# A change to a kernel

A Trainium2 kernel in Tile. Each change is traced through the code before it is run; then its result is given, and at the end why.

## The inputs

From the reference program:

~~~python
D_MODEL = 1024
BATCH = 1
SEQ = 256
DEPTH = 1
D_MIX = D_MODEL
RET_HEADS = 4
RET_DK = 128
RET_DV = 128
RET_CHUNK = 128
NSA_HEADS = 8
NSA_KV_GROUPS = 2
NSA_HPG = NSA_HEADS // NSA_KV_GROUPS
NSA_DH = 64
CMP_LEN = 32
CMP_STRIDE = 16
CMP_HID = 256
SEL_BLOCK = 64
SEL_TOPN = 16
WINDOW = 512
Q_BLOCK = 128
FORCED_SCORE = 1e9
ROPE_THETA = 10000.0
PEER_HEADS = 8
PEER_NKEYS = 128
PEER_EXPERTS = PEER_NKEYS * PEER_NKEYS
PEER_TOPK = 16
PEER_DQ = 256
PEER_DHALF = PEER_DQ // 2
PEER_TOK_BLOCK = 128
NORM_EPS = 1e-6
KV_COLS = NSA_KV_GROUPS * NSA_DH
IN_SPLITS = (RET_HEADS * RET_DK, RET_HEADS * RET_DK, RET_HEADS * RET_DV, RET_HEADS * RET_DV,
             NSA_HEADS * NSA_DH, KV_COLS, KV_COLS, KV_COLS, KV_COLS, KV_COLS, KV_COLS,
             NSA_HEADS * 3)
IN_COLS = sum(IN_SPLITS)
kernel_name = "hymba_retention_nsa_peer_block"
_drawn_inputs = setup_inputs
def setup_inputs(seed: int = 0) -> dict:
    key = jax.random.key(seed)
    ks = jax.random.split(key, 24)
    L = DEPTH
    def nrm(k, shape, s):
        return jax.random.normal(k, shape, jnp.float32) * s
    return {
        "x": nrm(ks[0], (BATCH, SEQ, D_MODEL), 1.0),
        "c": nrm(ks[1], (BATCH, D_MODEL), 1.0),
        "w_ada": nrm(ks[2], (L, D_MODEL, 6 * D_MODEL), 0.5 * D_MODEL ** -0.5),
        "b_ada": nrm(ks[3], (L, 6 * D_MODEL), 0.02),
        "g_norm_mix": 1.0 + nrm(ks[4], (L, D_MODEL), 0.02),
        "w_in": nrm(ks[5], (L, D_MODEL, IN_COLS), D_MODEL ** -0.5),
        "pe_cmp_k": nrm(ks[6], (L, CMP_LEN, NSA_DH), 0.1),
        "pe_cmp_v": nrm(ks[7], (L, CMP_LEN, NSA_DH), 0.1),
        "w_cmp_k1": nrm(ks[8], (L, CMP_LEN * NSA_DH, CMP_HID), (CMP_LEN * NSA_DH) ** -0.5),
        "b_cmp_k1": nrm(ks[9], (L, CMP_HID), 0.02),
        "w_cmp_k2": nrm(ks[10], (L, CMP_HID, NSA_DH), CMP_HID ** -0.5),
        "w_cmp_v1": nrm(ks[11], (L, CMP_LEN * NSA_DH, CMP_HID), (CMP_LEN * NSA_DH) ** -0.5),
        "b_cmp_v1": nrm(ks[12], (L, CMP_HID), 0.02),
        "w_cmp_v2": nrm(ks[13], (L, CMP_HID, NSA_DH), CMP_HID ** -0.5),
        "w_out": nrm(ks[14], (L, D_MIX, D_MODEL), D_MIX ** -0.5),
        "g_norm_ffn": 1.0 + nrm(ks[15], (L, D_MODEL), 0.02),
        "w_peer_q": nrm(ks[16], (L, D_MODEL, PEER_HEADS * PEER_DQ), D_MODEL ** -0.5),
        "peer_subkeys": nrm(ks[17], (L, PEER_HEADS, 2, PEER_NKEYS, PEER_DHALF), PEER_DHALF ** -0.5),
        "peer_down": nrm(ks[18], (L, PEER_EXPERTS, D_MODEL), D_MODEL ** -0.5),
        "peer_up": nrm(ks[19], (L, PEER_EXPERTS, D_MODEL), PEER_HEADS ** -0.5),
        "g_norm_final": 1.0 + nrm(ks[20], (D_MODEL,), 0.02),
    }
def setup_inputs(seed=0):
    import zlib
    import numpy as np
    out = dict(_drawn_inputs(seed))
    spreads = {}
    factors = {'b_ada': 3.115,
     'g_norm_mix': 7.646,
     'pe_cmp_k': 8.0,
     'pe_cmp_v': 7.506,
     'w_cmp_k1': 3.452,
     'b_cmp_k1': 8.0,
     'w_cmp_k2': 3.434,
     'b_cmp_v1': 40.92,
     'g_norm_ffn': 6.632,
     'g_norm_final': 8.257}
    for name, (base, spread) in spreads.items():
        noise = np.random.default_rng([zlib.crc32(name.encode()), seed]).standard_normal(out[name].shape)
        drawn = base * np.exp(spread * noise) if base else spread * noise
        out[name] = __import__('jax').numpy.asarray(drawn.astype(out[name].dtype))
    for name, factor in factors.items():
        out[name] = (out[name] * factor).astype(out[name].dtype)
    return out
~~~

## The kernel

This version passes the check below. Parts that the changes do not touch are left out, as marked.

~~~python
import math
from contextlib import ExitStack
import numpy as np
import concourse.bass as bass
import concourse.tile as tile
from concourse import mybir
from concourse.masks import make_identity
import concourse._compat as _compat
def _warn_once_fixed(msg, *args, **kwargs):
    pass
_compat.warn_once_per_call_stack = _warn_once_fixed
_compat.log.warn_once_per_call_stack = _warn_once_fixed
try:
    bass.log.warn_once_per_call_stack = _warn_once_fixed
except Exception:
    pass
F32 = mybir.dt.float32
F32R = mybir.dt.float32r
BF = mybir.dt.bfloat16
F16 = mybir.dt.float16
I32 = mybir.dt.int32
U32 = mybir.dt.uint32
AF = mybir.ActivationFunctionType
ALU = mybir.AluOpType
AX = mybir.AxisListType
PSUM = bass.MemoryType.PSUM
DRAM = bass.MemoryType.DRAM
P = 128
T = 256
D = 1024
KC = D // P
EPS = 1e-6
NEG = -1e30
TINY = float(np.finfo(np.float32).tiny)
NT = 128
WSC = 32768.0
RAW = 3
HB = 4
LB = 4
PRAW = 3
CQ = 1.7
CD = 1.15
GATE = 28
EARLY = 5
NF1 = 3
NF2 = 1
FAFTER = False
SPL = 1
CT = 1.1
AFTER = ("top",)
NCAND = 50
CAND = [(0, 0, 1, 16), (16, 1, 2, 8), (24, 2, 3, 5), (29, 3, 4, 4), (33, 4, 5, 3), (36, 5, 8, 2), (42, 8, 16, 1)]
def build(tc, I, out, dbg=None, stop=None):
    nc = tc.nc
    dbg = dbg or {}
    es = ExitStack()
    order = {"on": set()}
    class Ordered:
        def __init__(self, eng, name):
            self.eng, self.name = eng, name
        def __getattr__(self, name):
            fn = getattr(self.eng, name)
            def call(*a, **kw):
                i = fn(*a, **kw)
                if self.name in order["on"]:
                    tc.stamp_issue_order_token(i.ins, "start")
                return i
            return call
    V, S, G, PE = Ordered(nc.vector, "V"), Ordered(nc.scalar, "S"), nc.gpsimd, Ordered(nc.tensor, "PE")
    Q = Ordered(nc.sync, "Q")
    uid = [0]
    def mk(pool, shape, dt, tag, bufs=None):
        uid[0] += 1
        kw = {} if bufs is None else {"bufs": bufs}
        return pool.tile(list(shape), dt, tag=tag, name=f"{tag}_{uid[0]}", **kw)
    def dump(name, ap):
        if name in dbg:
            nc.gpsimd.dma_start(dbg[name], ap)
    def f(t):
        return t.bitcast(F32)
    pers = es.enter_context(tc.tile_pool(name="pers", bufs=1))
    stream = es.enter_context(tc.tile_pool(name="stream", bufs=3))
    psp = {}
    NB = {"S": 2, "T": 2, "C": 2, "O": 2, "acc": 4, "dn": 2, "w": 2}
    def psum_pool(name):
        if "es" in psp:
            psp["es"].close()
        psp["es"] = ExitStack()
        psp["p"] = psp["es"].enter_context(tc.tile_pool(name=name, bufs=1, space=PSUM, reuse_waits="tile"))
    psum_pool("ps1")
    dpool = es.enter_context(tc.tile_pool(name="dpool", bufs=1, space=DRAM))
    def bank(tag):
        return mk(psp["p"], (P, 512), F32, tag, bufs=NB[tag])
    ident = mk(pers, (P, P), F32, "ident")
    make_identity(nc, ident)
    x2d = mk(dpool, (P, 2, D), F32, "x2d")
    ga2d = mk(dpool, (1, D), F32, "ga2d")
    csd = mk(dpool, (1, D), F32, "csd")
    raws, splits, last = {}, {}, {}
    def load(key, src, shape=(P, D)):
        tag, bufs = {"A": ("rawA", 2), "B": ("rawB", 2), "wk": ("praw", PRAW), "wv": ("praw", PRAW)}.get(key[0], ("raw", RAW))
        r = mk(stream, (P, D), F32, tag, bufs=bufs)
        n = int(np.prod(shape[1:]))
        v = r[:, :n]
        if len(shape) == 3:
            v = v.rearrange("p (a b) -> p a b", a=shape[1])
        last["load"] = Q.dma_start(v, src)
        raws[key] = (r, n)
    def split(key, n=None):
        r, n = raws.pop(key)
        h = mk(stream, (P, D), F32R, "H", bufs=HB)
        l = mk(stream, (P, D), F32R, "L", bufs=LB)
        S.activation(h[:, :n], r[:, :n], AF.Copy)
        last["L"] = V.tensor_tensor(l[:, :n], r[:, :n], f(h[:, :n]), op=ALU.subtract)
        splits[key] = (h, l)
    def mm(o, a, b, start, stop):
        PE.matmul(o, a, b, start=start, stop=stop)
    def mm3(o, aH, aL, bH, bL, start, stop):
        PE.matmul(o, aH, bH, start=start, stop=False)
        PE.matmul(o, aH, bL, start=False, stop=False)
        PE.matmul(o, aL, bH, start=False, stop=stop)
    def rstd_of(pool, ss, n, inv, tag):
        v = mk(pool, (P, n), F32, tag + "v")
        V.tensor_scalar(v, ss, inv, EPS, op0=ALU.mult, op1=ALU.add)
# ... lines 125 to 129 left out
        V.tensor_tensor(t, y, y, op=ALU.mult)
        V.tensor_tensor(t, t, v, op=ALU.mult)
        V.tensor_scalar(t, t, -0.5, 1.5, op0=ALU.mult, op1=ALU.add)
        V.tensor_tensor(y, y, t, op=ALU.mult)
        return y
    def rstd_pair(pool, sa, sb, tag, between=lambda: None):
        u = mk(pool, (P, 1), F32, tag + "v")
        if sb is None:
            V.tensor_scalar(u, sa, D * EPS, None, op0=ALU.add)
        else:
            V.scalar_tensor_tensor(u, sa, sb, epsd, op0=ALU.add, op1=ALU.add)
        s = mk(pool, (P, 1), F32, tag + "s")
        S.activation(s, u, AF.Sqrt, scale=1.0 / D)
# ... lines 143 to 146 left out
        V.scalar_tensor_tensor(t, y, u, y, op0=ALU.mult, op1=ALU.mult)
# ... lines 148 to 150 left out
    pp = pre.enter_context(tc.tile_pool(name="pp", bufs=1))
    early = ExitStack()
    pe_ = early.enter_context(tc.tile_pool(name="pe", bufs=1))
    wk = early.enter_context(tc.tile_pool(name="wk", bufs=2))
# ... lines 155 to 158 left out
    def table(func, dep=None):
        t = mk(pers, (P, 1), F32, "tinyo", bufs=2)
        S.activation(t, tiny if dep is None else dep, func, scale=0.0)
    order["on"] = {"V", "S", "PE", "Q"}
    table(AF.Tanh)
# ... lines 164 to 169 left out
    for tt in range(2):
        Q.dma_start(xn[:, tt, :], I["x"][tt * P:(tt + 1) * P, :])
    adar = {}
    def load_ada(j):
        r = mk(pp, (P, D), F32, "adaraw", bufs=4)
        Q.dma_start(r, I["wadaT"][j])
        adar[j] = r
    load_ada(KC)
    load_ada(0)
    def row_bcast(dst, src, c0, tag="S", copy=lambda o, i: S.activation(o, i, AF.Copy)):
        for hf in range(2):
            b = bank(tag)
            for q in range(4):
                j = c0 + hf * 4 + q
                mm(b[:, q * P:(q + 1) * P], src[:, j:j + 1].to_broadcast([P, P]), ident, True, True)
            copy(dst[:, hf * 512:(hf + 1) * 512], b)
    cs = mk(pp, (P, D), F32, "cs")
    th = mk(pp, (P, KC), F32, "th")
    S.activation(th, ccol, AF.Tanh, scale=0.5)
    V.scalar_tensor_tensor(th, th, 1.0, ccol, op0=ALU.add, op1=ALU.mult)
# ... lines 190 to 192 left out
    late_copy = []
    row_bcast(cs, th, 0, "O", lambda o, i: late_copy.append((o, i)))
    V.tensor_copy(*late_copy[0])
    acc = mk(pers, (P, 48), F32, "acc")
    mod = mk(pers, (P, 48), F32, "mod")
    mcol = mk(pp, (P, 2, KC), F32, "mcol")
    def ada(j):
        if j not in adar:
            load_ada(j)
        w = adar.pop(j)
        V.scalar_tensor_tensor(w, w, 0.5, cs, op0=ALU.mult, op1=ALU.mult, accum_out=acc[:, j:j + 1])
    def ada_mod(a, b):
        V.tensor_tensor(mod[:, a:b], acc[:, a:b], badaT[:, a:b], op=ALU.add)
    def ada_m(n, a, b):
        s0 = (1 if n == 0 else 4) * KC
        V.scalar_tensor_tensor(mcol[:, n, a:b], mod[:, s0 + a:s0 + b], 1.0, gcols[:, n, a:b], op0=ALU.add, op1=ALU.mult)
    rest = [2 * KC + k for k in range(KC)] + [4 * KC + k for k in range(KC)] + [3 * KC + k for k in range(KC)]
    def filler(n=1):
        for _ in range(n):
            if rest:
                with (tc.issue_after(last["L"].ins) if FAFTER else ExitStack()):
                    ada(rest.pop(0))
    ss = mk(pp, (P, 2), F32, "ss")
    xT = mk(pe_, (P, KC, T), F32, "xT")
    for tt in range(2):
        xq = mk(stream, (P, D), F32, "praw", bufs=PRAW)
# ... lines 219 to 228 left out
    V.tensor_tensor(t1, r1, r1, op=ALU.mult)
    V.scalar_tensor_tensor(t1, t1, -0.5, v1, op0=ALU.mult, op1=ALU.mult)
    V.scalar_tensor_tensor(r1, t1, 1.5, r1, op0=ALU.add, op1=ALU.mult)
    dg1 = []
    for tt in range(2):
        dg = mk(pe_, (P, P), F32, f"dg1{tt}")
        V.tensor_scalar(dg, ident, r1[:, tt:tt + 1], None, op0=ALU.mult)
        dg1.append(dg)
    table(AF.Tanh, s1[:, 0:1])
    def x_product(i):
        b = bank("OC"[i // 2]).rearrange("p (a b) -> p a b", a=2)
        for kk in range(2):
            k = 2 * i + kk
            for tt in range(2):
                mm(b[:, kk, tt * P:(tt + 1) * P], xn[:, tt, k * P:(k + 1) * P], dg1[tt], True, True)
        return b
    def x_copy(i, b):
        S.activation(xT[:, 2 * i:2 * i + 2, :], b, AF.Copy)
# ... lines 247 to 252 left out
    NCB = 792
    def load_k(k):
        for j in (KC + k, k):
            if j not in adar:
                load_ada(j)
        load(("A", k), I["win_A"][k])
        load(("B", k), I["win_B"][k], (P, NCB))
    def m_col(k):
        V.tensor_scalar(mcol[:, 0, k:k + 1], acc[:, KC + k:KC + k + 1], gcols[:, 0, k:k + 1], gb[:, k:k + 1],
                        op0=ALU.mult, op1=ALU.add)
    highs = {}
    def a_high(k):
        r, _ = raws.pop(("A", k))
        h = mk(stream, (P, D), F32R, "H", bufs=HB)
        S.activation(h, r, AF.Copy)
        highs[k] = (r, h)
# ... lines 269 to 300 left out
        V.tensor_tensor(aL, ra, f(aH), op=ALU.subtract)
# ... lines 302 to 331 left out
    G.affine_select(negv, negv, pattern=[[0, 4], [-1, P]], compare_op=ALU.is_ge, fill=NEG, base=0,
                    channel_multiplier=1)
    G.tensor_copy(negm, negv)
    def rope(dst, src, tab, tt, nh, dh, v=0):
        ro = mk(wk, (P, 2, 512), F32, "sq", bufs=2)
        t1, t2 = ro[:, 0, :], ro[:, 1, :]
# ... lines 338 to 352 left out
    def c_split(c, i):
        if ("C", c, i) not in raws:
            load(("C", c, i), I["win_C"][c, i])
        split(("C", c, i))
# ... lines 357 to 371 left out
    def rope_r(src, tt):
        rn = mk(wk, (P, 512), F32, "rn", bufs=3)
        rope(rn, src, ropeR, tt, 4, 128)
        return rn
    def rope_rT(dst, rn, tt):
        b = bank("T")
        for q in range(4):
            PE.transpose(b[:, q * P:(q + 1) * P], rn[:, q * P:(q + 1) * P], ident)
        S.activation(dst[:, :, tt * P:(tt + 1) * P], b.rearrange("p (a b) -> p a b", a=4), AF.Copy)
    def kn_rope(tt):
        rope(kn[:, tt, :], pk[tt][:, :384], ropeN, tt, 6, 64)
        S.activation(vcn[:, tt, :], pk[tt][:, 384:], AF.Copy)
# ... lines 384 to 387 left out
    for tt in range(2):
# ... lines 389 to 434 left out
    for tt in range(2):
# ... lines 436 to 446 left out
    for tt in range(2):
# ... lines 448 to 453 left out
    def compress(kv):
        pe_t, b1_t, w2_t = cmpc[kv]
        b = bank("O")
        for tt in range(2):
# ... lines 458 to 463 left out
        for s in range(2):
            rows = slice(s * 64, (s + 1) * 64)
            bv = b[rows, :].rearrange("p (g t) -> p g t", g=2)
            for g in range(2):
                src = bv[:, g, s:s + 1]
                src = bass.AP(tensor=src.tensor, offset=src.offset, ap=[list(src.ap[0]), [2, 16], [16, 15]])
                V.tensor_tensor(blk[rows, :, g, :], src, pe_t[rows, :, None].to_broadcast([64, 16, 15]), op=ALU.add)
        b = bank("O")
        for i in range(4):
            key = ("w" + kv, i)
            load(key, I["w" + kv + "1"][:, i * 4:i * 4 + 4, :], (P, 4, 256))
            r, _ = raws.pop(key)
            for q in range(4):
                mm(b[:30, :256], blk[:, i * 4 + q].rearrange("p a b -> p (a b)"), r[:, q * 256:(q + 1) * 256],
# ... lines 478 to 488 left out
        V.tensor_tensor(w, u, u, op=ALU.mult)
        V.tensor_scalar(w, w, 0.044715, 1.0, op0=ALU.mult, op1=ALU.add)
        V.tensor_tensor(w, w, u, op=ALU.mult)
        S.activation(w, w, AF.Tanh, scale=math.sqrt(2.0 / math.pi))
        V.tensor_scalar(w, w, 1.0, 0.5, op0=ALU.add, op1=ALU.mult)
        V.tensor_tensor(hid, w, u, op=ALU.mult)
        b = bank("O")
        if kv == "k":
# ... lines 497 to 499 left out
            for g in range(2):
                rows = slice(g * 64, (g + 1) * 64)
                S.activation(kcT[rows, g, :15], b[rows, :15], AF.Copy)
        else:
            vc = mk(wk, (16, P), F32, "vc", bufs=1)
            for g in range(2):
# ... lines 506 to 513 left out
    compress("v")
    dump("kcT", kcT)
    dump("vblk", vblk)
    mixNH = mk(pp, (P, 4, T), F32R, "mixNH")
    mixNL = mk(pp, (P, 4, T), F32R, "mixNL")
    mixRH = mk(pp, (P, 4, T), F32R, "mixRH")
    mixRL = mk(pp, (P, 4, T), F32R, "mixRL")
    def cmp_softmax(tt):
# ... lines 522 to 526 left out
        V.tensor_tensor(s, b[:, :P].rearrange("p (h c) -> p h c", h=8),
                        cmask[:, tt, 0:1, :].to_broadcast([P, 8, 16]), op=ALU.add)
        m = mk(wk, (P, 8), F32, "cs_m")
        V.tensor_reduce(m, s, axis=AX.X, op=ALU.max)
        V.tensor_tensor(s, s, m[:, :, None].to_broadcast([P, 8, 16]), op=ALU.subtract)
        S.activation(s, s, AF.Exp)
        V.tensor_tensor(s, s, cmask[:, tt, 1:2, :].to_broadcast([P, 8, 16]), op=ALU.mult)
        V.tensor_reduce(m, s, axis=AX.X, op=ALU.add)
        V.tensor_scalar(m, m, TINY, None, op0=ALU.max)
        V.reciprocal(m, m)
        V.tensor_tensor(m, m, gate[:, tt, :, 0], op=ALU.mult)
        pc = mk(wk, (P, 8, 32), F32, "cs_p", bufs=1)
        G.memset(pc, 0.0)
        V.tensor_tensor(pc[:, :, :16], s, m[:, :, None].to_broadcast([P, 8, 16]), op=ALU.mult)
        b = bank("T")
        for g in range(2):
# ... lines 543 to 546 left out
    def attn_unit(tt, p):
        res = []
        heads = (0, 1)
        mx = mk(wk, (P, 4), F32, "a_mx", bufs=3)
        sm = mk(wk, (P, 4), F32, "a_sm", bufs=3)
# ... lines 552 to 554 left out
        if tt == 0:
# ... lines 556 to 558 left out
            mm(b, identb, negm.rearrange("p a b -> p (a b)"), False, True)
            V.tensor_reduce(mx, b.rearrange("p (a b) -> p a b", a=4), axis=AX.X, op=ALU.max, negate=True)
            bs = [b, b]
        else:
            for g in heads:
                b = bank("S")
                o = b.rearrange("p (a b) -> p a b", a=2)
                mm(b, qT[:, p, tq], keys[:, g].rearrange("p a b -> p (a b)"), True, False)
                mm(o[:, :, P:], identb, negm[:, :2, :], False, True)
                V.tensor_reduce(mx[:, g * 2:(g + 1) * 2], o, axis=AX.X, op=ALU.max, negate=True)
                bs.append(b)
        w = P * (tt + 1)
        for g in heads:
            pr = mk(wk, (P, 2, T), F32, "a_pr", bufs=7)
            for br in range(2):
                src = bs[g][:, g * 256 + br * P:g * 256 + br * P + P] if tt == 0 else bs[g][:, br * T:(br + 1) * T]
                S.activation(pr[:, br, :w], src, AF.Exp, bias=mx[:, g * 2 + br:g * 2 + br + 1],
                             accum_out=sm[:, g * 2 + br:g * 2 + br + 1])
            prs.append(pr)
        V.reciprocal(sm, sm)
        V.tensor_tensor(sm.rearrange("p (g b) -> p g b", g=2), sm.rearrange("p (g b) -> p g b", g=2),
                        gate[:, tt, p::4, 1:3], op=ALU.mult)
        for g in heads:
            for br in range(2):
                S.activation(prs[g][:, br, :w], prs[g][:, br, :w], AF.Copy,
# ... lines 584 to 591 left out
            S.activation(pT[:, :n, :], b[:, :n * P].rearrange("p (a b) -> p a b", a=n), AF.Copy)
            res.append(pT)
        return res
    def attn_pv(tt, p, res, pcT, ob):
        n = 2 * (tt + 1)
        for i in range(n + 1):
            for g in range(2):
                o = ob[g * 64:(g + 1) * 64, p * P:(p + 1) * P]
                if i < n:
                    br, m = i // (tt + 1), i % (tt + 1)
                    mm(o, vs[:, m, br * P + g * 64:br * P + (g + 1) * 64], res[g][:, i, :], i == 0, False)
                else:
                    mm(o, vblk[:, p, g * 64:(g + 1) * 64], pcT[:, g, :], False, True)
    def to_mix(mH, mL, tt, b):
        bv = b.rearrange("p (a b) -> p a b", a=4)
        tq = slice(tt * P, (tt + 1) * P)
        a = S.activation(mH[:, :, tq], bv, AF.Copy)
        b = V.tensor_tensor(mL[:, :, tq], bv, f(mH[:, :, tq]), op=ALU.subtract)
        return a, b
    def nsa(tt):
        pcT = cmp_softmax(tt)
        ob = bank("O")
        for p in range(4):
            res = attn_unit(tt, p)
            attn_pv(tt, p, res, pcT, ob)
        to_mix(mixNH, mixNL, tt, ob)
    decay = mk(pe_, (P, 4, T), F32, "xT")
    Q.dma_start(decay, I["decay"])
    sT = mk(pe_, (P, 4, T), F32, "sT")
    sT1 = mk(pe_, (P, 4, P), F32, "sT1")
    for hd in range(4):
        b = bank("S")
        mm(b[:, :T], krT[:, hd, :P], qrT[:, hd, :], True, True)
        mm(b[:, T:T + P], krT[:, hd, P:], qrT[:, hd, P:], True, True)
        V.tensor_tensor(sT[:, hd, :], b[:, :T], decay[:, hd, :], op=ALU.mult)
        V.tensor_tensor(sT1[:, hd, :], b[:, T:T + P], decay[:, hd, :P], op=ALU.mult)
    nsa(0)
    nsa(1)
    rv = mk(pe_, (P, 2, 512), F32, "rv")
    prv = half(1, lambda i: None, NF1)
    for tt in range(2):
        S.activation(rv[:, tt, :], prv[tt], AF.Copy)
    yns = []
    for tt in range(2):
        mv = mk(wk, (P, 4, 2), F32, "mv")
        b = bank("O")
        for hd in range(4):
            o = b[:, hd * P:(hd + 1) * P]
            vh = slice(hd * P, (hd + 1) * P)
            if tt == 0:
                mm(o, sT[:, hd, :P], rv[:, 0, vh], True, True)
            else:
                mm(o, sT[:, hd, P:T], rv[:, 0, vh], True, False)
                mm(o, sT1[:, hd, :], rv[:, 1, vh], False, True)
        for hd in range(4):
# ... lines 647 to 653 left out
        for hd in range(4):
            vh = slice(hd * P, (hd + 1) * P)
            V.tensor_scalar(yn[:, vh], b[:, vh], mv[:, hd, 0:1], ry[:, hd:hd + 1], op0=ALU.subtract, op1=ALU.mult)
        yns.append(yn)
    prg = half(2, lambda i: None, NF2)
    for tt in range(2):
        sg = mk(wk, (P, 512), F32, "sg", bufs=2)
        yn = yns[tt]
        S.activation(sg, prg[tt], AF.Tanh, scale=0.5)
        V.scalar_tensor_tensor(sg, sg, 1.0, prg[tt], op0=ALU.add, op1=ALU.mult)
        V.scalar_tensor_tensor(yn, yn, 0.5, sg, op0=ALU.mult, op1=ALU.mult)
        dump(f"ret{tt}", yn)
        b = bank("T")
        for q in range(4):
# ... lines 668 to 671 left out
    wop = pre.enter_context(tc.tile_pool(name="wo", bufs=1, reuse_waits="tile"))
    wos = []
    for k in range(KC):
        load(("wout", k), I["wout"][k])
        r, _ = raws.pop(("wout", k))
        h = mk(wop, (P, D), F32R, f"woH{k}")
        l = mk(wop, (P, D), F32R, f"woL{k}")
        S.activation(h, r, AF.Copy)
        V.tensor_tensor(l, r, f(h), op=ALU.subtract)
        wos.append((h, l))
        filler()
    filler(99)
# ... lines 684 to 693 left out
    for tt in range(2):
        tq = slice(tt * P, (tt + 1) * P)
        xm = [mk(wop, (P, 512), F32, "xm", bufs=3) for _ in range(2)]
        cuts = (0, 512, 1024) if tt == 0 else (0, 512, 768, 1024)
        for j, (c0, c1) in enumerate(zip(cuts, cuts[1:])):
            hs = slice(c0, c1)
            b = bank("CCO"[j])[:, :c1 - c0]
            for i, k in enumerate((4, 5, 6, 7, 0, 1, 2, 3)):
                mH, mL = (mixRH, mixRL) if k < 4 else (mixNH, mixNL)
                h, l = wos[k]
                for n, (a, w) in enumerate(((mH, h), (mH, l), (mL, h))):
# ... lines 705 to 714 left out
        V.tensor_scalar(dg, ident, y, t, op0=ALU.mult, op1=ALU.mult)
        bs = [bank("T"), bank("T")]
        if tt:
            for hf in range(2):
                s4 = mod[:, 3 * KC + hf * 4:3 * KC + hf * 4 + 4]
                mm(bs[hf].rearrange("p (a b) -> p a b", a=4), ident, s4[:, :, None].to_broadcast([P, 4, P]), True, False)
        for hf, b in enumerate(bs):
            ks = slice(hf * 4, hf * 4 + 4)
            for q in range(4):
                mm(b[:, q * P:(q + 1) * P], xm[hf][:, q * P:(q + 1) * P], dg, not tt, not tt or q == 3)
            bv = b.rearrange("p (a b) -> p a b", a=4)
            if tt:
# ... lines 727 to 729 left out
            for q in range(4):
                k = hf * 4 + q
                S.activation(h2H[:, k, tq], bv[:, q, :], AF.Identity, bias=shift[k])
                V.scalar_tensor_tensor(h2L[:, k, tq], bv[:, q, :], shift[k], f(h2H[:, k, tq]), op0=ALU.add,
                                       op1=ALU.subtract)
    dump("x2", xn)
    dump("h2T", f(h2H))
    spill = nc.gpsimd.dma_start(x2d, xn)
    behind.close()
    for i in range(3):
        load(("wq", i), I["wq"][i])
    pre.close()
    if stop == "prefix":
        Q.dma_start(out[0:P, :], f(h2H).rearrange("p a b -> p (a b)")[:, :D])
        psp["es"].close()
        es.close()
        return
    psum_pool("ps3")
    gt = es.enter_context(tc.tile_pool(name="gt", bufs=2, reuse_waits="tile"))
    vlo = es.enter_context(tc.tile_pool(name="vlo", bufs=1, reuse_waits="tile"))
    vls = mk(vlo, (P, (NT // 2 + 4) * T), F32, "VL")
    VL = vls[:, :NT // 2 * T].rearrange("p (a b) -> p a b", a=NT // 2)
    small = vls[:, NT // 2 * T:]
    late = ExitStack()
    tabs = late.enter_context(tc.tile_pool(name="tabs", bufs=1, side="right", reuse_waits="tile"))
    tks = ExitStack()
    tk = tks.enter_context(tc.tile_pool(name="tk", bufs=1, side="right", reuse_waits="tile"))
    WG = 4
    tab = small[:, :T].bitcast(F16).rearrange("p (a b) -> p a b", a=2)
    tabw = small[:, T:T + T // 2].bitcast(F16)
    tabl = small[:, 2 * T:3 * T]
    iow = small[:, 3 * T:4 * T].bitcast(F16).rearrange("p (a b) -> p a b", b=WG)
    subT = mk(tk, (P, 16, P), F32, "subT")
    ioi = mk(tk, (P, P, WG), I32, "ioi")
    with tc.issue_after(spill.ins):
        nc.gpsimd.dma_start(subT, I["subT"])
        G.iota(ioi, pattern=[[1, P], [0, WG]], base=0, channel_multiplier=0)
    V.tensor_copy(iow, ioi)
    ioj = mk(tk, (P, NCAND, 16), BF, "ioj")
    V.tensor_copy(ioj, ioi[:, :NCAND, 0:1].to_broadcast([P, NCAND, 16]))
    tv1 = [mk(tk, (P, 16, 16), F32, f"tv1_{t}") for t in range(2)]
    ti1 = [mk(tk, (P, 16, 16), U32, f"ti1_{t}") for t in range(2)]
    VH = []
    state = {"t0": 0, "na": 0}
    def vtile(n):
        return VL[:, n, :] if n < NT // 2 else VH[0][:, n - NT // 2, :]
    def q_unit(i):
        h, l = splits.pop(("wq", i))
        b = bank("acc")[:, :T]
        for k in range(KC):
            ks = slice(k * P, (k + 1) * P)
            mm3(b, h[:, ks], l[:, ks], h2H[:, k, :], h2L[:, k, :], k == 0, k == KC - 1)
        q = mk(tk, (P, T), F32, "qTi", bufs=2)
        S.activation(q, b, AF.Copy)
        return i, q
    def score_unit(i, q):
        b = bank("w")[:, :T].rearrange("p (a b) -> p a b", a=2)
        for tt in range(2):
            mm(b[:, tt, :], q[:, tt * P:(tt + 1) * P], subT[:, i, :], True, True)
        s = mk(tk, (P, 2, P), F32, "sco", bufs=8)
        S.activation(s, b, AF.Copy)
        return s
    def top16(src, vals, idx, n, tag):
        V.max(vals[:, 0:8], src)
        V.max_index(idx[:, 0:8], vals[:, 0:8], src)
        s2 = mk(tk, (P, n), F32, tag, bufs=2)
        V.match_replace(s2, vals[:, 0:8], src, -3.0e38)
        V.max(vals[:, 8:16], s2)
        V.max_index(idx[:, 8:16], vals[:, 8:16], s2)
    def top_gen(sc):
        for i in range(16):
            while i not in sc:
                yield None
            b = sc.pop(i)
            for tt in range(2):
                top16(b[:, tt, :], tv1[tt][:, i, :], ti1[tt][:, i, :], P, "s2")
                yield 1.1
        for tt in range(2):
            fi = mk(tk, (P, 8, 2, 16), F32, "fi", bufs=2)
            V.tensor_copy(fi, ti1[tt].rearrange("p (a b) c -> p a b c", b=2))
            V.tensor_scalar(fi[:, :, 0, :], fi[:, :, 0, :], 128.0, None, op0=ALU.mult)
            v4 = tv1[tt].rearrange("p (a b) c -> p a b c", b=2)
            cand = mk(tk, (P, 8, NCAND), F32, "cand", bufs=2)
            cidx = mk(tk, (P, 8, NCAND), F32, "cidx", bufs=2)
            for src, dst in ((v4, cand), (fi, cidx)):
                for o, a0, a1, nb in CAND:
                    n = (a1 - a0) * nb
                    V.tensor_tensor(dst[:, :, o:o + n].rearrange("p h (a b) -> p h a b", b=nb),
                                    src[:, :, 0, a0:a1, None].to_broadcast([P, 8, a1 - a0, nb]),
                                    src[:, :, 1, None, 0:nb].to_broadcast([P, 8, a1 - a0, nb]), op=ALU.add)
                yield 1.1
            tv = mk(tk, (P, 8, 16), F32, "tv", bufs=2)
            tp = mk(tk, (P, 8, 16), U32, "tp", bufs=2)
            tpf = mk(tk, (P, 8, 16), BF, "tpf", bufs=2)
            ev = mk(tk, (P, 8, 16), F32, "ev", bufs=2)
            pend = None
            for p in range(8):
                top16(cand[:, p, :], tv[:, p, :], tp[:, p, :], NCAND, "s3")
                V.tensor_copy(tpf[:, p, :], tp[:, p, :])
                oh = mk(tk, (P, NCAND, 16), BF, "oh", bufs=2)
                V.tensor_tensor(oh, ioj, tpf[:, p:p + 1, :].to_broadcast([P, NCAND, 16]), op=ALU.is_equal)
                oe = mk(tk, (P, NCAND, 16), F32, "oe", bufs=3)
                G.tensor_tensor(oe, oh, cidx[:, p, :, None].to_broadcast([P, NCAND, 16]), op=ALU.mult)
                if pend is not None:
                    V.tensor_reduce(ev[:, p - 1, :], pend.rearrange("p j k -> p k j"), axis=AX.X, op=ALU.add)
                pend = oe
                yield 2.1
            V.tensor_reduce(ev[:, 7, :], pend.rearrange("p j k -> p k j"), axis=AX.X, op=ALU.add)
            ex = mk(tk, (P, 8, 16), F32, "ex", bufs=2)
            V.tensor_tensor(ex, tv, tv[:, :, 0:1].to_broadcast([P, 8, 16]), op=ALU.subtract)
            S.activation(ex, ex, AF.Exp)
            sm = mk(tk, (P, 8), F32, "smx", bufs=2)
            V.tensor_reduce(sm, ex, axis=AX.X, op=ALU.add)
            V.reciprocal(sm, sm)
            V.tensor_tensor(ex, ex, sm[:, :, None].to_broadcast([P, 8, 16]), op=ALU.mult)
            ei = mk(tk, (P, P), I32, "ei", bufs=2)
            V.tensor_copy(ei, ev.rearrange("p a b -> p (a b)"))
            e1 = mk(tk, (P, 2, P), I32, "e1", bufs=2)
            V.tensor_scalar(e1[:, 0, :], ei, 7, None, op0=ALU.arith_shift_right)
            V.tensor_scalar(e1[:, 1, :], ei, 127, None, op0=ALU.bitwise_and)
            ef = mk(tk, (P, 2, P), F32, "ef", bufs=2)
            V.tensor_copy(ef, e1)
            yield 1.3
            b = bank("w")[:, :3 * P].rearrange("p (a b) -> p a b", a=3)
            PE.transpose(b[:, 0, :], ef[:, 0, :], ident)
            PE.transpose(b[:, 1, :], ef[:, 1, :], ident)
            PE.transpose(b[:, 2, :], ex.rearrange("p a b -> p (a b)"), ident)
            tq = slice(tt * P, (tt + 1) * P)
            S.activation(tab[:, :, tq], b[:, 0:2, :], AF.Copy)
            wt = mk(tk, (P, P), F32, "wt", bufs=2)
            S.activation(wt, b[:, 2, :], AF.Copy, scale=WSC)
            dump(f"e{tt}", ev)
            dump(f"w{tt}", ex)
            V.tensor_copy(tabw[:, tq], wt)
            V.tensor_tensor(tabl[:, tq], wt, tabw[:, tq], op=ALU.subtract)
            yield 1.0
    def w_gen(ohp):
        half = NT // 2
        for gi in range(T // 4):
            t0 = gi * 4
            oh = []
            for n in (1, 0):
                o = mk(ohp, (P, P, WG), F16, f"o{n}")
                V.tensor_tensor(o, iow, tab[:, n, None, t0:t0 + WG].to_broadcast([P, P, WG]), op=ALU.is_equal)
                oh.append(o)
            ow = [mk(ohp, (P, P, WG), F16, f"ow{n}") for n in range(2)]
            V.tensor_tensor(ow[0], oh[1], tabw[:, None, t0:t0 + WG].to_broadcast([P, P, WG]), op=ALU.mult)
            for t in range(WG):
                S.activation(ow[1][:, :, t], oh[1][:, :, t], AF.Copy, scale=tabl[:, t0 + t:t0 + t + 1])
            b = bank("w").rearrange("p (a b) -> p a b", a=4)
            for t in range(WG):
                for n in range(2):
                    mm(b[:, t, :], oh[0][:, :, t], ow[n][:, :, t], n == 0, n == 1)
            yield 1.0
            bv = b.rearrange("p t i -> p i t")
            na = state["na"]
            for i0, buf in ((0, VL), (half, VH[0])):
                a = min(max(na - i0, 0), half)
                o = buf[:, :, t0:t0 + 4]
                if a:
                    V.scalar_tensor_tensor(o[:, :a, :], bv[:, i0:i0 + a, :], 1.0 / WSC, o[:, :a, :], op0=ALU.mult,
                                           op1=ALU.mult)
                if a < half:
                    S.activation(o[:, a:, :], bv[:, i0 + a:i0 + half, :], AF.Copy, scale=1.0 / WSC)
            state["t0"] = t0 + 4
            yield 0.4
    def down_unit(n):
        h, l = splits.pop(("down", n))
        b = bank("dn" if phase == "up" or n % 3 == 2 else "acc")[:, :T]
        for k in range(KC):
            ks = slice(k * P, (k + 1) * P)
# ... lines 901 to 910 left out
    acc_o = []
    tl = VL.rearrange("p a b -> p (a b)")
    def gate_unit(m):
        cs2 = tl[:, 0:D]
        sm = tl[:, 5 * D:6 * D]
        id2, cols2, ga, row = sm[:, :P], sm[:, P:P + 72], sm[:, 2 * P:2 * P + KC], sm[:KC, 3 * P:4 * P]
        if m == 0:
            Q.dma_start(cs2, csd.to_broadcast([P, D]))
            Q.dma_start(cols2, I["cols"])
            make_identity(nc, id2)
        elif m <= KC:
            j = 5 * KC + m - 1
            w = tl[:, (1 + m % 4) * D:(2 + m % 4) * D]
            Q.dma_start(w, I["wadaT"][j])
            V.scalar_tensor_tensor(w, w, 0.5, cs2, op0=ALU.mult, op1=ALU.mult, accum_out=ga[:, m - 1:m])
        elif m == KC + 1:
            V.tensor_tensor(ga, ga, cols2[:, 5 * KC:6 * KC], op=ALU.add)
            b = bank("w")
            PE.transpose(b[:KC, :P], ga, id2)
            S.activation(row, b[:KC, :P], AF.Copy)
            Q.dma_start(ga2d.rearrange("o (k p) -> (o k) p", k=KC), row)
    def up_units(js, ap):
        ops = []
        for j in js:
            h, l = splits.pop(("up", j))
            v = vtile(j)
            a1 = mk(ap, (P, T), F32R, "a1", bufs=3)
            a2 = mk(ap, (P, T), F32R, "a2", bufs=3)
            S.activation(a1, v, AF.Copy)
            V.tensor_tensor(a2, v, f(a1), op=ALU.subtract)
            ops.append((j, h, l, a1, a2))
        if len(js) > 1:
            table(AF.Sqrt, f(ops[-1][3])[:, 0:1])
        for tt in range(2):
            tq = slice(tt * P, (tt + 1) * P)
            for hf in range(2):
                parts = 2 if len(js) > 1 and tt and hf else 1
                w = 512 // parts
                for c0 in range(0, 512, w):
                    for j, h, l, a1, a2 in ops:
                        for n, (a, b) in enumerate(((a1, h), (a1, l), (a2, h))):
                            mm(acc_o[tt][hf][:, c0:c0 + w], a[:, tq], b[:, hf * 512 + c0:hf * 512 + c0 + w],
                               j == 0 and n == 0, j == NUP - 1 and n == 2 and c0 + w == 512)
    NDN = NT if not dbg.get("_nt") else dbg["_nt"]
    NUP = NDN
    units = [("wq", i) for i in range(16)]
    side = []
    issued_u = [3]
    splitted = [0]
    seq = list(units)
    dn = list(range(NDN))
    seq += [("down", n) for n in dn]
    upn = [0]
    PRE = 4
    def load_to(i):
        while issued_u[0] <= i and issued_u[0] < len(seq):
            u = seq[issued_u[0]]
            load(u, I[u[0]][u[1]])
            issued_u[0] += 1
    def split_to(i):
        while splitted[0] <= i and splitted[0] < len(seq):
            with ExitStack() as late_:
                if splitted[0] < EARLY:
                    for a in mixed:
                        late_.enter_context(tc.issue_after(a.ins))
                split(seq[splitted[0]])
            splitted[0] += 1
    gen = None
    sc = {}
    phase = "top"
    gen = top_gen(sc)
    ohs = ExitStack()
    i = 0
    credit = 0.0
    qs = []
    apool = None
    LAST = 3
    while i < len(seq):
        load_to(i + PRE)
        split_to(i + SPL)
        u, n = seq[i]
        if phase == "up" and i == len(seq) - LAST:
            split_to(len(seq) - 1)
            up_units([m for _, m in seq[i:]], apool)
            break
        ready, qs = qs, []
        if u == "wq":
            qs.append(q_unit(n))
        for j, q in ready:
            sc[j] = score_unit(j, q)
        if u == "down":
            down_unit(n)
        elif u == "up":
            up_units([n], apool)
            if n >= GATE and n % 4 == 0:
                gate_unit((n - GATE) // 4)
        i += 1
        credit = min(credit + (CQ if u == "wq" else CT if phase == "top" else CD), 3.0)
        while gen is not None and credit > 0:
            try:
                with (tc.issue_after(last["L"].ins) if phase in AFTER else ExitStack()):
                    c = next(gen)
            except StopIteration:
                c = 0
                if phase == "top":
                    tks.close()
                    vhi = es.enter_context(tc.tile_pool(name="vhi", bufs=1, reuse_waits="tile"))
                    VH.append(mk(vhi, (P, NT // 2, T), F32, "VH"))
                    ohp = ohs.enter_context(tc.tile_pool(name="ohp", bufs=2, side="right", reuse_waits="tile"))
                    gen = w_gen(ohp)
                    phase = "w"
                else:
                    gen = None
                    phase = "up"
                    ohs.close()
                    late.close()
                    apool = es.enter_context(tc.tile_pool(name="ap", bufs=2, side="right", reuse_waits="tile"))
                    acc_o += [[bank("acc"), bank("acc")], [bank("acc"), bank("acc")]]
                    rest = seq[issued_u[0]:]
                    head = seq[:issued_u[0]]
                    new = []
                    j = 0
                    for m, uu in enumerate(rest):
                        new += [("up", j), uu]
                        j += 1
                    new += [("up", m) for m in range(j, NUP)]
                    seq = head + new
                    dump("V", VL)
            if c is None:
                break
            credit -= c
# ... lines 1042 to 1044 left out
    nc.gpsimd.dma_start(x2s, x2d)
    nc.gpsimd.dma_start(g2s, ga2d.to_broadcast([P, D]))
    nc.gpsimd.dma_start(gfs, I["gfin"].to_broadcast([P, D]))
    order["on"] = {"V", "S", "PE", "Q"}
    ys = [tl[:, (4 + tt) * D:(5 + tt) * D] for tt in range(2)]
    jk = tl[:, 6 * D:7 * D]
    ss3 = [mk(apool, (P, 3), F32, f"ss3{tt}") for tt in range(2)]
    def gated(tt, c0, c1):
        return acc_o[tt][c0 // 512][:, c0 % 512:c0 % 512 + c1 - c0], ys[tt][:, c0:c1], x2s[:, tt, c0:c1], g2s[:, c0:c1]
    def y_mult(*p):
        b, y, x2, g2 = gated(*p)
        V.tensor_tensor(y, b, g2, op=ALU.mult)
    def y_add(*p):
        b, y, x2, g2 = gated(*p)
        V.tensor_tensor(y, y, x2, op=ALU.add)
    def y_sq(i, tt, c0, c1):
        S.activation(jk[:, c0:c1], ys[tt][:, c0:c1], AF.Square, accum_out=ss3[tt][:, i:i + 1])
    def y_g(eng, tt, c0, c1):
        eng.tensor_tensor(ys[tt][:, c0:c1], ys[tt][:, c0:c1], gfs[:, c0:c1], op=ALU.mult)
    def put(hf, tt):
        (nc.scalar if hf and tt else nc.sync).dma_start(out[tt * P:(tt + 1) * P, hf * 512:(hf + 1) * 512],
                                           ys[tt][:, hf * 512:(hf + 1) * 512])
    lo, hi, h0, h1 = (0, 512), (512, 1024), (512, 768), (768, 1024)
# ... lines 1068 to 1072 left out
    y_mult(1, *lo)
    r0 = rstd_pair(apool, ss3[0][:, 0:1], ss3[0][:, 1:2], "r30", lambda: y_add(1, *lo))
    V.tensor_tensor(r0[0], r0[0], r0[1], op=ALU.mult)
    y_sq(0, 1, *lo)
# ... lines 1077 to 1088 left out
    V.tensor_tensor(ss3[1][:, 0:1], ss3[1][:, 0:1], ss3[1][:, 1:2], op=ALU.add)
    r1 = rstd_pair(apool, ss3[1][:, 0:1], ss3[1][:, 2:3], "r31", lambda: y_g(V, 1, *h1))
    for hf, c in enumerate((lo, hi)):
        y = ys[1][:, c[0]:c[1]]
# ... lines 1093 to 1096 left out
_NAMES = ["x", "wadaT", "cols", "win_A", "win_B", "win_C", "wout", "pekT", "wk1", "bk1T",
          "wk2", "pevT", "wv1", "bv1T", "wv2", "wq", "subT", "down", "up", "gfin", "ropeN", "ropeR", "decay", "cmask",
          "rep", "bmask"]
def kernel(**inputs):
# ... lines 1101 to 1105 left out
    for n in _NAMES:
        a = host[n]
        arrays[f"in_{n}_dram"] = a
        aps[n] = nc.dram_tensor(f"in_{n}_dram", a.shape, mybir.dt.from_np(a.dtype), kind="ExternalInput").ap()
    o = nc.dram_tensor("out_0_dram", (T, D), F32, kind="ExternalOutput").ap()
# ... lines 1111 to 1114 left out
def host_arrays(i):
# ... lines 1116 to 1122 left out
    rq, rk, rv, rg, nq, kc, vc, ks, vs, kw, vw, gt = np.split(
        w, np.cumsum([512, 512, 512, 512, 512, 128, 128, 128, 128, 128, 128]), axis=1)
    perm = [0, 4, 1, 5, 2, 6, 3, 7]
    nq = nq.reshape(D, 8, 64)[:, perm].reshape(D, 512)
# ... lines 1127 to 1142 left out
    def rope_table(d):
        inv = np.float32(10000.0) ** (-np.arange(0, d, 2, dtype=np.float32) / np.float32(d))
        a = pos[:, None] * inv[None, :]
        c, s = np.cos(a), np.sin(a)
        t = np.stack([np.concatenate([c, c], 1), np.concatenate([-s, s], 1)], 1)
        return t.reshape(2, P, 2, d).transpose(1, 0, 2, 3).astype(np.float32)
# ... lines 1149 to 1169 left out
~~~

## The check

Each version is built for the chip and then run in the instruction-level simulator with its race detector on. The run must end, and the outputs must be finite and agree with the reference within bounds. A version can fail by a data race, a semaphore race, a deadlock, NaN or inf, wrong values, a read of memory that it has not written, or a refusal by the build. The simulator fills memory that was never written with NaN and refuses most reads of bytes that still belong to an earlier tile. Tile gives a tile its slot at its first write; tiles of one tag take their slots in the order in which the code first writes them, while other ready work may be reordered; a deadlock over slots is found when the kernel is built.

## Change 1, to the kernel above

~~~diff
--- before.py
+++ after.py
@@ -46,6 +46,7 @@
 NF2 = 1
 FAFTER = False
 SPL = 1
+ZC = 2048
 CT = 1.1
 AFTER = ("top",)
 NCAND = 50
@@ -96,6 +97,8 @@
     x2d = mk(dpool, (P, 2, D), F32, "x2d")
     ga2d = mk(dpool, (1, D), F32, "ga2d")
     csd = mk(dpool, (1, D), F32, "csd")
+    wd2 = mk(dpool, (NT * P, P), F32, "wd")
+    wd = wd2.rearrange("a (b o) -> (a b) o", o=1)
     raws, splits, last = {}, {}, {}
     def load(key, src, shape=(P, D)):
         tag, bufs = {"A": ("rawA", 2), "B": ("rawB", 2), "wk": ("praw", PRAW), "wv": ("praw", PRAW)}.get(key[0], ("raw", RAW))
@@ -625,6 +628,11 @@
         mm(b[:, T:T + P], krT[:, hd, P:], qrT[:, hd, P:], True, True)
         V.tensor_tensor(sT[:, hd, :], b[:, :T], decay[:, hd, :], op=ALU.mult)
         V.tensor_tensor(sT1[:, hd, :], b[:, T:T + P], decay[:, hd, :P], op=ALU.mult)
+    zero = mk(pe_, (P, ZC), F32, "zero")
+    G.memset(zero, 0.0)
+    wz = wd2.rearrange("(p a) b -> p (a b)", p=P)
+    for i in range(NT * P // ZC):
+        G.dma_start(wz[:, i * ZC:(i + 1) * ZC], zero)
     nsa(0)
     nsa(1)
     rv = mk(pe_, (P, 2, 512), F32, "rv")
@@ -747,7 +755,7 @@
     psum_pool("ps3")
     gt = es.enter_context(tc.tile_pool(name="gt", bufs=2, reuse_waits="tile"))
     vlo = es.enter_context(tc.tile_pool(name="vlo", bufs=1, reuse_waits="tile"))
-    vls = mk(vlo, (P, (NT // 2 + 4) * T), F32, "VL")
+    vls = mk(vlo, (P, NT // 2 * T + 576), F32, "VL")
     VL = vls[:, :NT // 2 * T].rearrange("p (a b) -> p a b", a=NT // 2)
     small = vls[:, NT // 2 * T:]
     late = ExitStack()
@@ -755,16 +763,22 @@
     tks = ExitStack()
     tk = tks.enter_context(tc.tile_pool(name="tk", bufs=1, side="right", reuse_waits="tile"))
     WG = 4
-    tab = small[:, :T].bitcast(F16).rearrange("p (a b) -> p a b", a=2)
-    tabw = small[:, T:T + T // 2].bitcast(F16)
-    tabl = small[:, 2 * T:3 * T]
-    iow = small[:, 3 * T:4 * T].bitcast(F16).rearrange("p (a b) -> p a b", b=WG)
+    tab = small[:, :P].bitcast(F16).rearrange("p (a b) -> p a b", a=2)
+    tabw = small[:, P:P + P // 2].bitcast(F16)
+    tabl = small[:, 192:320]
+    iow = small[:, 320:576].bitcast(F16).rearrange("p (a b) -> p a b", b=WG)
     subT = mk(tk, (P, 16, P), F32, "subT")
     ioi = mk(tk, (P, P, WG), I32, "ioi")
+    tok = mk(tk, (P, 1), I32, "tok")
+    tokf = mk(tk, (P, 1), F32, "tokf")
     with tc.issue_after(spill.ins):
         nc.gpsimd.dma_start(subT, I["subT"])
         G.iota(ioi, pattern=[[1, P], [0, WG]], base=0, channel_multiplier=0)
+        G.iota(tok, pattern=[[P, 1]], base=0, channel_multiplier=1)
     V.tensor_copy(iow, ioi)
+    V.tensor_copy(tokf, tok)
+    exd = mk(tabs, (P, 8, 16), F32, "exd")
+    eid = mk(tabs, (P, 8, 16), I32, "eid")
     ioj = mk(tk, (P, NCAND, 16), BF, "ioj")
     V.tensor_copy(ioj, ioi[:, :NCAND, 0:1].to_broadcast([P, NCAND, 16]))
     tv1 = [mk(tk, (P, 16, 16), F32, f"tv1_{t}") for t in range(2)]
@@ -804,7 +818,7 @@
             for tt in range(2):
                 top16(b[:, tt, :], tv1[tt][:, i, :], ti1[tt][:, i, :], P, "s2")
                 yield 1.1
-        for tt in range(2):
+        for tt in (1, 0):
             fi = mk(tk, (P, 8, 2, 16), F32, "fi", bufs=2)
             V.tensor_copy(fi, ti1[tt].rearrange("p (a b) c -> p a b c", b=2))
             V.tensor_scalar(fi[:, :, 0, :], fi[:, :, 0, :], 128.0, None, op0=ALU.mult)
@@ -822,32 +836,36 @@
             tp = mk(tk, (P, 8, 16), U32, "tp", bufs=2)
             tpf = mk(tk, (P, 8, 16), BF, "tpf", bufs=2)
             ev = mk(tk, (P, 8, 16), F32, "ev", bufs=2)
-            pend = None
             for p in range(8):
                 top16(cand[:, p, :], tv[:, p, :], tp[:, p, :], NCAND, "s3")
                 V.tensor_copy(tpf[:, p, :], tp[:, p, :])
-                oh = mk(tk, (P, NCAND, 16), BF, "oh", bufs=2)
-                V.tensor_tensor(oh, ioj, tpf[:, p:p + 1, :].to_broadcast([P, NCAND, 16]), op=ALU.is_equal)
-                oe = mk(tk, (P, NCAND, 16), F32, "oe", bufs=3)
-                G.tensor_tensor(oe, oh, cidx[:, p, :, None].to_broadcast([P, NCAND, 16]), op=ALU.mult)
-                if pend is not None:
-                    V.tensor_reduce(ev[:, p - 1, :], pend.rearrange("p j k -> p k j"), axis=AX.X, op=ALU.add)
-                pend = oe
-                yield 2.1
-            V.tensor_reduce(ev[:, 7, :], pend.rearrange("p j k -> p k j"), axis=AX.X, op=ALU.add)
-            ex = mk(tk, (P, 8, 16), F32, "ex", bufs=2)
+                yield 0.8
+            ex = exd if tt else mk(tk, (P, 8, 16), F32, "ex", bufs=1)
             V.tensor_tensor(ex, tv, tv[:, :, 0:1].to_broadcast([P, 8, 16]), op=ALU.subtract)
             S.activation(ex, ex, AF.Exp)
             sm = mk(tk, (P, 8), F32, "smx", bufs=2)
             V.tensor_reduce(sm, ex, axis=AX.X, op=ALU.add)
             V.reciprocal(sm, sm)
             V.tensor_tensor(ex, ex, sm[:, :, None].to_broadcast([P, 8, 16]), op=ALU.mult)
-            ei = mk(tk, (P, P), I32, "ei", bufs=2)
+            for p in range(8):
+                oh = mk(tk, (P, NCAND, 16), BF, "oh", bufs=2)
+                V.tensor_tensor(oh, ioj, tpf[:, p:p + 1, :].to_broadcast([P, NCAND, 16]), op=ALU.is_equal)
+                oe = mk(tk, (P, NCAND, 16), F32, "oe", bufs=2)
+                V.tensor_tensor(oe, oh, cidx[:, p, :, None].to_broadcast([P, NCAND, 16]), op=ALU.mult)
+                V.tensor_reduce(ev[:, p, :], oe.rearrange("p j k -> p k j"), axis=AX.X, op=ALU.add)
+                if tt:
+                    V.tensor_scalar(ev[:, p, :], ev[:, p, :], float(P), tokf, op0=ALU.mult, op1=ALU.add)
+                    V.tensor_copy(eid[:, p, :], ev[:, p, :])
+                    put_weights(p)
+                yield 1.8
+            if tt:
+                continue
+            ei = mk(tk, (P, P), I32, "ei", bufs=1)
             V.tensor_copy(ei, ev.rearrange("p a b -> p (a b)"))
-            e1 = mk(tk, (P, 2, P), I32, "e1", bufs=2)
+            e1 = mk(tk, (P, 2, P), I32, "e1", bufs=1)
             V.tensor_scalar(e1[:, 0, :], ei, 7, None, op0=ALU.arith_shift_right)
             V.tensor_scalar(e1[:, 1, :], ei, 127, None, op0=ALU.bitwise_and)
-            ef = mk(tk, (P, 2, P), F32, "ef", bufs=2)
+            ef = mk(tk, (P, 2, P), F32, "ef", bufs=1)
             V.tensor_copy(ef, e1)
             yield 1.3
             b = bank("w")[:, :3 * P].rearrange("p (a b) -> p a b", a=3)
@@ -856,16 +874,29 @@
             PE.transpose(b[:, 2, :], ex.rearrange("p a b -> p (a b)"), ident)
             tq = slice(tt * P, (tt + 1) * P)
             S.activation(tab[:, :, tq], b[:, 0:2, :], AF.Copy)
-            wt = mk(tk, (P, P), F32, "wt", bufs=2)
+            wt = mk(tk, (P, P), F32, "wt", bufs=1)
             S.activation(wt, b[:, 2, :], AF.Copy, scale=WSC)
-            dump(f"e{tt}", ev)
-            dump(f"w{tt}", ex)
             V.tensor_copy(tabw[:, tq], wt)
             V.tensor_tensor(tabl[:, tq], wt, tabw[:, tq], op=ALU.subtract)
             yield 1.0
+    sync = mybir.DependencyInfo(mybir.DependencyClass.Sync, mybir.DependencyReason.DATA)
+    placed = []
+    def put_weights(p):
+        group = []
+        for k in range(16):
+            i = G.indirect_dma_start(wd, bass.IndirectOffsetOnAxis(ap=eid[:, p, k:k + 1], axis=0),
+                                     exd[:, p, k:k + 1], None, compute_op=ALU.add)
+            tc.stamp_issue_order_token(i.ins, "places")
+            for o in group:
+                tc.declare_no_dep(i.ins, o.ins, reason="a head's places all differ")
+            if not group:
+                for o in placed:
+                    tc.add_manual_dep(i.ins, o.ins.name, sync, reason="the head before has been added")
+            group.append(i)
+        placed[:] = group
     def w_gen(ohp):
         half = NT // 2
-        for gi in range(T // 4):
+        for gi in range(P // 4):
             t0 = gi * 4
             oh = []
             for n in (1, 0):
@@ -934,6 +965,7 @@
         for j in js:
             h, l = splits.pop(("up", j))
             v = vtile(j)
+            V.tensor_tensor(v[:, P:], v[:, P:], wts.pop(j), op=ALU.mult)
             a1 = mk(ap, (P, T), F32R, "a1", bufs=3)
             a2 = mk(ap, (P, T), F32R, "a2", bufs=3)
             S.activation(a1, v, AF.Copy)
@@ -966,6 +998,12 @@
         while issued_u[0] <= i and issued_u[0] < len(seq):
             u = seq[issued_u[0]]
             load(u, I[u[0]][u[1]])
+            if u[0] == "up":
+                w = mk(apool, (P, P), F32, "wt2", bufs=2)
+                i_ = Q.dma_start(w, wd2[u[1] * P:(u[1] + 1) * P, :])
+                for o in placed:
+                    tc.add_manual_dep(i_.ins, o.ins.name, sync, reason="all heads have been added")
+                wts[u[1]] = w
             issued_u[0] += 1
     def split_to(i):
         while splitted[0] <= i and splitted[0] < len(seq):
@@ -975,6 +1013,7 @@
                         late_.enter_context(tc.issue_after(a.ins))
                 split(seq[splitted[0]])
             splitted[0] += 1
+    wts = {}
     gen = None
     sc = {}
     phase = "top"
~~~

### Trace

1. The hunks, in order.
- `ZC = 2048`: width of a zero tile.
- `wd2` (16384 × 128 fp32, DRAM pool), `wd` its flat [2097152, 1] view.
- `zero` in `pe_` (8192 B per partition), GpSimd memset, 8 DMAs into `wd2`.
- `vls` loses 448 columns; `tab`, `tabw`, `tabl`, `iow` repacked in `small`, the first three one token tile wide.
- `tok`, `tokf` (pool `tk`), `exd`, `eid` (pool `tabs`) added.
- `top_gen` runs tt = 1, then 0.
- The one-hot loop moves after the softmax, its multiply from G to V; tt = 1 forms `eid` and calls `put_weights`; tags `ex`, `ei`, `e1`, `ef` drop to 1 buf, `oe` to 2.
- `wt` to 1 buf; `put_weights`: 16 accumulating scatters per head into `wd`, manual edges.
- `w_gen` covers 128 tokens.
- `up_units` multiplies `v[:, P:]` by `wts.pop(j)`.
- `load_to` loads a `wt2` tile (`apool`, bufs=2) per up unit on Q.
- `wts = {}`.

2. Zero fill. `wz` is [128, 16384]; 16384 // 2048 = 8 DMAs cover columns 0..2047 up to 14336..16383, so all of `wd2` is written before any accumulate reads it. `zero` is written by `G.memset(zero, 0.0)`, SBUF, legal for GpSimd. No edge from these DMAs is declared away; only scatter pairs get `declare_no_dep`. The tile adds 8 KiB to `pe_`; the other tiles of the early pools are in left-out lines, so the total cannot be formed. This remains an open risk.

3. Layout of `small`: `tab` fp32 columns 0..127 = 256 F16 = [2, 128]; `tabw` 128..191 = 128 F16; `tabl` 192..319; `iow` 320..575 = 512 F16 = [128, 4]. The ranges are disjoint and end at 576. `if tt: continue` means `tq` is only 0..128, and `w_gen` reads t0 = 0..124 plus 4. In bounds.

4. Scatter indices. `pattern=[[P, 1]]` has count 1 and `channel_multiplier=1`, so `tok[p] = p`. Index = e·128 + p, largest 16383·128 + 127 = 2097151, the last row of `wd` and below 2^24, so exact in the fp32 ALU. The Trainium skill, "DMA: Bandwidth & Descriptors", says that indices within one scatter must be unique and that accumulating DMAs on the same bytes must wait for each other. Within one DMA p differs per partition. Within a head the 16 picks of a token are distinct candidates, so distinct experts. Across heads, the first DMA of a group waits on all of `placed`; members 1..15 have only the "places" issue-order token behind it on GpSimd, so they are issued after that wait. Whether the detector credits this is left open. `put_weights` is defined before the generator first runs.

5. Removed lines. `pend` only delayed the reduce; `oh`, `oe` and the reduce are now all on V in program order with tracked dependences. Tags at bufs=1 are allocated once (tt = 0 only). `oe` at 2 is read straight after its write.

6. Values of the second token half. `w_gen` never writes columns 128..255 of `VL`/`VH`; `down_unit` is partly left out, so whether it leaves the bare activation there for every n is not shown. If it does, `wd2[j*P:(j+1)*P]` holds row = expert within tile j, column = token, which matches `v[:, P:]`.

7. The `wt2` slots. Does a load need a slot whose release depends on work ordered behind it? `load_to(i + PRE)` has PRE = 4 and runs before the compute of trip i. Per up unit the code writes on Q: `load(u, ...)` (tag `raw`, RAW = 3), then `Q.dma_start(w, ...)`. The only reader of a `wt2` tile is `V.tensor_tensor(v[:, P:], v[:, P:], wts.pop(j), ...)` in `up_units`. With 2 slots, wt(j+2) needs the multiply of unit j.

8. The interleaved part, if `rest` is not empty at the switch: seq = ..., u0, d, u1, d, u2, d. At trip i = u0, items up to i+4 = u2 are loaded, so wt0, wt1, wt2 are traced before multiply 0. wt2 waits for multiply 0, which needs wt0 and `vtile(0)`; on V, the splits traced before it (u0 and the next d) need `raw` loads issued ahead of wt2. Multiply 0 runs, wt2 proceeds. No cycle here, even with Q and V in program order.

9. The pure-up part, `new += [("up", m) for m in range(j, NUP)]`, always present. Take m = 100. Trip m−2 = 98 issues raw(102), wt(102); trip 99 issues raw(103), wt(103). Q program order: raw(101), wt(101), raw(102), wt(102), raw(103). V program order: split(99), mult(98), split(100), mult(99), split(101), mult(100). wt(102) needs mult(100), which follows split(101), which needs raw(101), issued earlier. raw(102) needs raw(99) released by split(99). raw(103) needs split(100). mult(99) needs wt(99), issued long before. Every wait points to something earlier in Q order: wt(k) needs only raw(k−1) and wt(k−2). The queue is throttled, but this steady state has no cycle.

10. The tail. `LAST = 3`; at i = len − 3, unit 125: `split_to(len(seq) - 1)` splits 127 (126 came from `split_to(i + SPL)`), then `up_units([125, 126, 127])`. `load_to` has issued raw(127), wt(127) in trip 123. wt(127) needs mult(125). V order: split(126), split(127), mult(125), a2(125), mult(126), mult(127). split(127) needs raw(127), which is ahead of wt(127) on Q and behind wt(126), which needs mult(124), done in the trip before. So split(127) runs, mult(125) frees a slot, wt(127) loads. H and L hold three live splits of 4 slots; `a1`, `a2` have 3. No cycle.

11. Other Q traffic in the up phase: `gate_unit` DMAs are traced after `up_units([n])` of the same trip, so in the pure-up part they stand behind wt(n+4), which needs mult(n+2). The V instruction `scalar_tensor_tensor(w, w, 0.5, cs2, ...)` needs that DMA and is traced before mult(n+1). In strict program order on both Q and V this would be a cycle. The gate DMA has a different tag and writes into `tl`, and Tile may reorder other ready work; `order["on"]` is set again before the final part, which suggests it is cleared in left-out lines. With reordering the gate DMA passes the waiting wt load, or mult(n+1) and mult(n+2) pass the gate op. Not certain, but possible.

12. Reads of `wd2` on Q: manual edges to the last head's 16 scatters; earlier heads completed before that group's first DMA. `exd`/`eid` sit in `tabs`, closed by `late.close()` after the scatters are traced. `apool` is set before any up unit enters `seq`.

13. Weighing. No fault is certain from the printed lines. Possible ones, by order of meeting: SBUF overflow from the 8 KiB `zero` at build, a slot deadlock through `wt2` and `gate_unit`, a reported race between heads. The riskiest new access is the accumulate into `wd`, closed by `tc.add_manual_dep(..., reason="the head before has been added")` with the issue-order token. The forecast is a pass, held loosely.

Verdict before the run: it passes the check (chance of passing: 50 in 100).

### Result

The version failed with a data race.

~~~text
RaceCondition: Single-core race (core 0)
READ(wd_5_74) without proper synchronization with prior op WRITE(wd_5_74) that updates DMASW1_49 to 192, but this READ only waited on DMASW1_49 >= 176. Both are SDMA packets (numbered per (queue, engine) ring, over the whole run, in the order their producers registered them): prior is packet #89 on SWDGE queue 0 (qPoolDynamic) engine 0; current is packet #93 on SWDGE queue 0 (qPoolDynamic) engine 0: same ring (engine 0), but no packet from #89 up to (not including) #93 carries DMB, and a bit on the later packet itself orders nothing before it. Remedy: DMB on the earlier packet (or one between  [cut]
Prior Instruction I-3885 :  PL DMACopy wait:S[DMASW1_49]>=176 out=[dt.float32@wd_5_74_set:[[1, 2097152], [1, 1]]] in=[dt.float32@exd_458_1979_set+78:[[128, 128], [1, 1]], dt.int32@eid_459_1980_set+78:[[128, 128], [1, 1]], R[Pool_last_index_3883]] queue=qPoolDynamic mode=Copy oob_is_err=True cce_op=AluOpType.add single_packet=False ant_dge_precooked=False  update:S[DMASW1_49]+=16
Current Instruction I-3939 :  PL DMACopy wait:S[DMASW5_49]>=176 out=[dt.float32@wd_5_74_set:[[1, 2097152], [1, 1]]] in=[dt.float32@exd_458_1979_set+83:[[128, 128], [1, 1]], dt.int32@eid_459_1980_set+83:[[128, 128], [1, 1]], R[Pool_last_index_3937]] queue=qPoolDynamic mode=Copy oob_is_err=True cce_op=AluOpType.add single_packet=False ant_dge_precooked=False  update:S[DMASW5_49]+=16
~~~

## Trying a fix

The message sets head 4's scatter k = 14 (I-3885, `exd`+78) against the read of head 5's k = 3 (I-3939, `exd`+83). The reader knows `DMASW1_49` only at 176; the writer takes it to 192. The message is cut in its remedy. Packets #89 and #93 are four apart, the program positions five: likely head 5's k = 0 was scheduled behind its later members. Only k = 0 carries edges to `placed`, under `if not group`. `declare_no_dep` frees members from their group, so, contrary to step 4, the "places" token evidently did not keep them behind k = 0. Ring order does not order a read after a write. Each scatter needs its own edges to the whole preceding head; head 0 has the same gap towards the zero fills, so these seed `placed`.

~~~diff
--- before.py
+++ after.py
@@ -629,9 +629,10 @@
         V.tensor_tensor(sT[:, hd, :], b[:, :T], decay[:, hd, :], op=ALU.mult)
         V.tensor_tensor(sT1[:, hd, :], b[:, T:T + P], decay[:, hd, :P], op=ALU.mult)
+    zeros = []
     zero = mk(pe_, (P, ZC), F32, "zero")
     G.memset(zero, 0.0)
     wz = wd2.rearrange("(p a) b -> p (a b)", p=P)
     for i in range(NT * P // ZC):
-        G.dma_start(wz[:, i * ZC:(i + 1) * ZC], zero)
+        zeros.append(G.dma_start(wz[:, i * ZC:(i + 1) * ZC], zero))
     nsa(0)
     nsa(1)
@@ -881,5 +882,5 @@
             yield 1.0
     sync = mybir.DependencyInfo(mybir.DependencyClass.Sync, mybir.DependencyReason.DATA)
-    placed = []
+    placed = list(zeros)
     def put_weights(p):
         group = []
@@ -890,7 +891,6 @@
             for o in group:
                 tc.declare_no_dep(i.ins, o.ins, reason="a head's places all differ")
-            if not group:
-                for o in placed:
-                    tc.add_manual_dep(i.ins, o.ins.name, sync, reason="the head before has been added")
+            for o in placed:
+                tc.add_manual_dep(i.ins, o.ins.name, sync, reason="the head before has been added")
             group.append(i)
         placed[:] = group
~~~

Whichever scatter of a head is issued first, it now waits for all 16 of the head before, and head 0 for the eight zero fills; completion then chains from head to head. Within a head the places differ, so no wait is needed there. The edges point backwards only and add no slot or space. What remains is what this race may have hidden: the `wt2` loads, and the values of the second token half, which rest on left-out lines of `down_unit`. A pass is likelier than not. Chance of passing: 68 in 100.

The patched version passed the check.

The pass shows that the patched version meets the check; it was not run on a chip. The edges in `put_weights` cure the fault and keep the whole change. That head 0 "has the same gap" is unproven.

## Why change 1 failed

The rule comes from the Trainium skill, "DMA: Bandwidth & Descriptors": an accumulate must wait for the semaphore of an earlier DMA on the same bytes, since a shared ring does not order them. Before the change `w_gen` built both token halves without accumulating DMAs, so nothing needed this order. A chip can lose an addend where a token picks the same expert in both heads; whether these inputs lose one was not run.

The trace in hindsight. Step 4 found the place: "members 1..15 have only the "places" issue-order token behind it on GpSimd, so they are issued after that wait." The "so" was assumed: no printed line shows that the token holds them behind k = 0. The step left open only whether the detector credits this order, not whether the order exists, and step 13 called the access "closed by" the manual edge "with the issue-order token".

The printed code gave reason to doubt it: `tc.declare_no_dep(i.ins, o.ins, ...)` is applied to every earlier member of the group, k = 0 included, and step 11 had itself noted that Tile may reorder ready work.

Step 12 holds, since the k = 0 edges chain through all heads. The counts of steps 2, 3 and 7 to 10 recount correctly. Step 2's "written before any accumulate reads it" is an order, which does not follow from the count; for members 1..15 of head 0 it is unproven without the seeded edges. The patched version keeps the 8 KiB `zero` and `wt2` with bufs=2, so the overflow and deadlock that step 13 listed ahead of the race, by order of meeting, did not arise in the check.

To carry over. Where accumulating DMAs on one tensor are grouped with `declare_no_dep`, check that every member of a group, not only the first, is ordered after the completion of each earlier DMA whose bytes it may share, by its own Sync edges or through an instruction that is shown to come before it and that waits for them. An issue-order token is not a completion wait, and a step that rests on one stays open until the code shows which instructions it orders.
